# A change to a kernel

A Trainium2 kernel in raw Bass. Each change is traced through the code before it is run; then its result is given, and at the end why.

## The inputs

From the reference program:

~~~python
D_MODEL = 1024
BATCH = 1
SEQ = 1024
DEPTH = 1
DEC_BATCH = 8
DEC_SEQ = 1
PAST_LEN = 8192
PAGE_SIZE = 128
MIX_WIDTH = D_MODEL // 4
N_BRANCH = 4
RWKV_HEAD = 64
RWKV_HEADS = MIX_WIDTH // RWKV_HEAD
RWKV_DECAY_LORA = 32
RWKV_AAA_LORA = 32
RWKV_GATE_LORA = 64
RWKV_PROJ = 3 * MIX_WIDTH + RWKV_DECAY_LORA + RWKV_AAA_LORA + RWKV_GATE_LORA
RWKV_GN_EPS = 64e-5
POOL_WINDOWS = (2, 4, 8, 16)
POOL_GROUPS = 4
POOL_GROUP_WIDTH = MIX_WIDTH // POOL_GROUPS
POOL_HIST = 15
CONV_KERNEL = 31
CONV_HIST = CONV_KERNEL - 1
CONV_LN_EPS = 1e-5
SSM_HEAD_DIM = 64
SSM_HEADS = MIX_WIDTH // SSM_HEAD_DIM
SSM_GROUPS = 2
SSM_STATE = 128
SSM_CONV_KERNEL = 4
SSM_CONV_HIST = SSM_CONV_KERNEL - 1
SSM_CHUNK = 128
SSM_CONV_DIM = MIX_WIDTH + 2 * SSM_GROUPS * SSM_STATE
SSM_PROJ = MIX_WIDTH + SSM_CONV_DIM + SSM_HEADS
OFF_POOL = RWKV_PROJ
OFF_CONV = OFF_POOL + MIX_WIDTH
OFF_SSM = OFF_CONV + 2 * MIX_WIDTH
OFF_GATE = OFF_SSM + SSM_PROJ
IN_PROJ = OFF_GATE + N_BRANCH * D_MODEL
~~~

The reference program's inputs, by name, type and shape:

~~~text
x_prompt: float32 [1, 1024, 1024]
x_sample: float32 [8, 1, 1024]
state_rwkv_shift: float32 [1, 8, 896]
state_rwkv_wkv: float32 [1, 8, 4, 64, 64]
state_pool: float32 [1, 8, 15, 256]
state_conv: float32 [1, 8, 30, 256]
state_ssm_conv: float32 [1, 8, 3, 768]
state_ssm: float32 [1, 8, 4, 64, 128]
norm_mix_g: float32 [1, 1024]
w_in: float32 [1, 1024, 6788]
rwkv_mu: float32 [1, 896]
rwkv_w0: float32 [1, 256]
rwkv_w2: float32 [1, 32, 256]
rwkv_a0: float32 [1, 256]
rwkv_a2: float32 [1, 32, 256]
rwkv_g2: float32 [1, 64, 256]
rwkv_kk: float32 [1, 256]
rwkv_ka: float32 [1, 256]
rwkv_rk: float32 [1, 4, 64]
rwkv_ln_g: float32 [1, 256]
rwkv_ln_b: float32 [1, 256]
pool_w: float32 [1, 4, 64, 64]
pool_scale: float32 [1, 256]
conv_w: float32 [1, 31, 256]
conv_b: float32 [1, 256]
conv_ln_g: float32 [1, 256]
conv_ln_b: float32 [1, 256]
ssm_conv_w: float32 [1, 4, 768]
ssm_conv_b: float32 [1, 768]
ssm_dt_bias: float32 [1, 4]
ssm_a_log: float32 [1, 4]
ssm_d: float32 [1, 4]
ssm_norm_g: float32 [1, 256]
w_branch: float32 [1, 4, 256, 1024]
w_out: float32 [1, 1024, 1024]
norm_ffn_g: float32 [1, 1024]
moe_router_group_w: float32 [1, 1024, 4]
moe_router_group_b: float32 [1, 4]
moe_router_expert_w: float32 [1, 1024, 16]
moe_router_expert_b: float32 [1, 16]
moe_w_gate: float32 [1, 16, 1024, 256]
moe_w_up: float32 [1, 16, 1024, 256]
moe_w_down: float32 [1, 16, 256, 1024]
final_norm_g: float32 [1024]
~~~

## The kernel

This version passes the check below. Parts that the changes do not touch are left out, as marked.

~~~python
from contextlib import ExitStack
import numpy as np
import concourse.bass as bass
from concourse import mybir
F32 = mybir.dt.float32
I32 = mybir.dt.int32
ALU = mybir.AluOpType
ACT = mybir.ActivationFunctionType
AX = mybir.AxisListType.X
P = 128
D = 1024
TP = 1024
NSMP = 8
T = TP + NSMP
KT = D // P
NCH = 3
CW = T // NCH
PAD = 30
PW = PAD + T
HD = 64
RC = 64
SC = 128
NITER = TP // SC
CONVK = 31
SSMK = 4
POOLH = 15
NE = 16
NG = 4
HID = 256
BR = 4
DECAY_SCALE = float(np.exp(-0.5))
S_POOL, S_CA, S_CG, S_Z, S_XBC, S_R, S_K, S_V, S_LORA = 0, 2, 4, 6, 8, 14, 16, 18, 20
NSLOT = 21
O_POOL, O_RWKV, O_CONV, O_SSM = 0, 2, 4, 6
N_GATE0 = NSLOT
N_BR0 = N_GATE0 + BR * KT
N_OUT0 = N_BR0 + KT
N_W = N_OUT0
# ... lines 39 to 44 stand in the diff
GUC = 4
S = P // NS
NSLOTS = (2 * T + NE * (S - 1)) // S
STEPS = (NSLOTS + NS - 1) // NS
ROUND = 1.5 * 2 ** 23
NPAIR = 5
HT2 = T // 2
QT = T // 4
GUESS = [0, 4, 8, 13]
VEC = {}
_n = 0
for _name, _w in [("mu", 7), ("w0", 2), ("a0", 2), ("kkw", 2), ("ka", 2), ("rk", 2), ("ln_g", 2), ("ln_b", 2),
                  ("pool_scale", 2), ("conv_b", 2), ("conv_ln_g", 2), ("conv_ln_b", 2), ("ssm_b", 6), ("ssm_d", 2),
                  ("ssm_g", 2), ("g_mix", 8), ("conv_w", 2 * CONVK), ("ssm_w", 6 * SSMK),
                  ("dt_bias", 4), ("a_log", 4), ("r_bias", 20)]:
    VEC[_name] = (_n, _w)
    _n += _w
NVEC = _n
CST = {}
_n = 0
for _name, _w in [("ident", P), ("ones", P), ("bones", P), ("tri", P), ("m_strict_incl", 2 * RC), ("m_lev1_up", RC),
                  ("m_lev1_low", RC), ("m_lev_low", 5 * RC), ("eye64", RC), ("rcount", 2 * 16), ("rwin", 2), ("rank4", 4),
                  ("valid", NTT), ("tokv", 2 * NTT), ("count", P), ("restart", NE * NTT), ("part", 1), ("eye4", S), ("guess", NS), ("dummy", STEPS)]:
    CST[_name] = (_n, _w)
    _n += _w
NCST = _n
NORM_EPS, LN_EPS, GN_EPS = 1e-6, 1e-5, 64e-5
NSMALL_IN = 4 + 2 + 2 + 6
NSMALL_OUT = 1 + 2 + 6 + 1
LEVELS = (2, 4, 8, 16, 32)
def constants():
    c = np.zeros((P, NCST), np.float32)
    def put(name, a):
        o, w = CST[name]
        c[:a.shape[0], o:o + w] = a.reshape(a.shape[0], w)
    i = np.arange(P)
    same = (i[:, None] // RC) == (i[None, :] // RC)
    r, j = i[:, None] % RC, np.arange(RC)[None, :]
    upper = (r < j).astype(np.float32)
    incl = (r <= j).astype(np.float32)
    def level_up(b):
        return (((r // (2 * b)) == (j // (2 * b))) & ((r // b) % 2 == 0) & ((j // b) % 2 == 1)).astype(np.float32)
    def level_low(b):
        return (((r // (2 * b)) == (j // (2 * b))) & ((r // b) % 2 == 1) & ((j // b) % 2 == 0)).astype(np.float32)
    put("ident", np.eye(P))
    put("ones", np.ones((P, P)))
    put("bones", same.astype(np.float32))
    put("tri", (i[:, None] <= i[None, :]).astype(np.float32))
    put("m_strict_incl", np.stack([upper, incl], 1))
    put("m_lev1_up", -level_up(1))
    put("m_lev1_low", -level_low(1))
    put("m_lev_low", np.stack([level_low(b) for b in LEVELS], 1))
    put("eye64", r == j)
    win = np.array([[2, 8], [4, 16]])[i // HD]
    put("rcount", 1.0 / np.minimum(np.arange(16)[None, None, :] + 1, win[:, :, None]))
# ... lines 100 to 113 left out
        self.eng, self.sem, self.n = eng, sem, 0
# ... lines 115 to 118 left out
def build(nc, ins, outs):
    ctx = ExitStack()
    with ctx:
# ... lines 122 to 124 left out
        def sem(name):
            if name not in sems:
                sems[name] = ctx.enter_context(nc.semaphore(name))
            return sems[name]
# ... lines 129 to 136 left out
        wring = sb("wring", [P, 2, KT, P])
        arena = sb("arena", [P, NSLOT * PW + KT * T + 4 * TP])
        HO = NSLOT * PW
        PR = arena[:, 0:HO].rearrange("p (s w) -> p s w", s=NSLOT)
        H = arena[:, HO:HO + KT * T].rearrange("p (k t) -> p k t", k=KT)
# ... lines 142 to 150 left out
        stage = sb("stage", [P, 3, CW])
# ... lines 152 to 166 left out
        ps = ctx.enter_context(nc.psum_tensor("ps", [P, 8, 512], F32))
# ... lines 168 to 183 left out
        def chunk(c):
            return slice(c * CW, (c + 1) * CW)
        def row(slot, a=0, b=T):
# ... lines 187 to 189 left out
        def ps3(b, w=CW):
            return ps[:, b:b + 3, 0:w]
        def as3(ap):
            return ap.rearrange("p (c w) -> p c w", c=NCH)
# ... lines 194 to 196 left out
        x_t = carve(0, KT, T)
        X_PARTS = ((0, 1), (1, 2), (2, 4), (4, 6), (6, 8))
        STG = stage[:, :, :].rearrange("p a b -> p (a b)")
        RS0 = STG
        SG, AA, LL, TM = carve(0, 2, T), carve(2 * T, 2, T), carve(4 * T, 2, T), carve(6 * T, 2, T)
        PA, PB = carve(8 * T, PW), carve(8 * T + PW, PW)
        RESET = STG[:, 0:TP]
        def spare(start, *shape):
            n = int(np.prod(shape))
            assert start + n <= 6 * PW
            return arena[:, start:start + n].rearrange("p (a b c) -> p a b c", a=shape[0], b=shape[1])
        SW, W = spare(0, 2, NSMP, HD), spare(1024, 2, NSMP, HD)
        XB = [spare(2048 + 1024 * j, 2, NSMP, HD) for j in range(4)]
        W2, SH, BX = spare(0, 2, NSMP, P), spare(2048, 2, NSMP, P), spare(4096, 2, NSMP, P)
        ROWS_T = pool_w[:, 0, :]
        w_dt_flat = w_dt[:, :, :].rearrange("p a b -> p (a b)")
        DT_S, DA_S, DX_S, Y_S, ZS, SA_S = (w_dt_flat[:, 16 * j:16 * j + 16].rearrange("p (a b) -> p a b", a=2) for j in range(6))
        XSS = carve(9520, 6, NSMP)
        XSW = carve(9568, 6, NSMP, SSMK)
        CHW = carve(8 * T + 2 * PW, NSMP, CONVK)
        NL, NLB, X1, TT, U = (carve(256 * j, 4, RC) for j in range(5))
        BM, MK = carve(1280, 4, RC), carve(1792, 4, 2, RC)
        VT, BTT, KTT = (carve(2304 + 256 * j, 4, RC) for j in range(3))
        XN, SA, ST = (carve(3072 + 128 * j, 2, RC) for j in range(3))
        XC = carve(9480, 6, SC)
        HT = carve(10248, 2, P)
        ACB, EE, EA = (carve(3584 + 512 * j, 4, P) for j in range(3))
        XDT, XTE = carve(5120, 2, P), carve(5376, 2, P)
        BTOK, GM = carve(5632, 2, P), carve(5888, 2, P)
        SX, SZ = carve(6144, 6, SC), carve(6912, 2, SC)
        AT, TE, DEC = (smallv2[:, 4 * j:4 * j + 4] for j in range(3))
        HEADS = (slice(0, 64), slice(64, 128))
        def k_of(i, t, c):
            o = i * SC + c * RC
            return kk[:, t, o:o + RC]
        def b_of(i, t, c):
            o = i * SC + c * RC
            return bb[:, t, o:o + RC]
        def rkv_of(slot, i, t, c):
            o = i * SC + c * RC
            return row(slot + t, o, o + RC)
        def dt_of(t, i):
            return t[:, i:i + 1, :].rearrange("p a b -> p (a b)")
        V1, V2, V3, V4, V5 = (carve(2 * j * T, 2, T) for j in range(5))
        PAIRW = [[kk_ring(0), kk_ring(1)], [wring[:, 1, :, :], wring[:, 0, :, :]]]
        BS = [carve(4 * HT2 * j, 4, HT2) for j in range(4)]
        AS = [arena[:, HO + KT * T + 2 * TP + 512 * j:HO + KT * T + 2 * TP + 512 * (j + 1)].rearrange("p (k m) -> p k m", k=4)
              for j in range(4)]
        PQ = [row(11, QT * q, QT * q + QT) for q in range(2)]
        UQ = [row(10, QT * q, QT * q + QT) for q in range(2)]
        VQ = [row(10, QT * q + 2 * QT, QT * q + 3 * QT) for q in range(2)]
        TML = PR[:, 12:14, PAD:]
        def cols(side, q):
            return slice(side * HT2 + q * QT, side * HT2 + (q + 1) * QT)
        def pmm(t, k, q):
# ... lines 252 to 257 stand in the diff
        def bc(ap, shape):
            return ap.to_broadcast(shape)
        def mid(ap, n):
            return ap.unsqueeze(1).to_broadcast([ap.shape[0], n, ap.shape[1]])
        def last(ap, n):
            return ap.unsqueeze(len(ap.shape)).to_broadcast(list(ap.shape) + [n])
        PRF = arena
        GB = [PRF[:, S_XBC * PW:S_XBC * PW + BR * T].rearrange("p (b t) -> p b t", b=BR), carve(4 * T, BR, T)]
        GP = carve(8 * T, 2, CW)
        X2 = PRF[:, 8 * PW:8 * PW + NTT * D].rearrange("p (n d) -> p n d", n=NTT)
        WO = [PRF[:, o:o + KT * HALF].rearrange("p (k m) -> p k m", k=KT) for o in (17 * PW, HO + KT * T)]
        GAIN = wring[:, :, :, :].rearrange("p a k m -> p a (k m)")
        H2 = [carve(9024, D), carve(6956, D)]
        HF = carve(0, 2, KT, P)
        SMC, LC = carve(8 * T, HALF), carve(8 * T + HALF, 2, P)
        ORD = [NTT - 1] + list(range(NTT - 1))
        SMCS = [SMC, carve(6197, HALF)]
        TS = [arena[:, 2048 * j:2048 * (j + 1)].rearrange("p (k m) -> p k m", k=4) for j in range(4)]
        SS_ = [carve(4149 + 512 * j, 4, P) for j in range(4)]
        _c = CST["m_strict_incl"][0]
        def mm_of(t, k):
            return 13 * NPAIR + 7 * t + k + (2 if t or k > 1 else 0)
        def ev_of(t, k):
            return 12 * NPAIR + 2 + 11 * t + k
        def sum_of(t, k):
            return 4 * NPAIR + 4 + (k if t == 0 else 4 * t + 4 + k)
        P1S, U2S, VS_ = cst[:, _c:_c + HALF], joins[:, :], SMCS[1]
        w_r = carve(10048, KT, 32)
        RO = 3 * T
        LG, EX = carve(RO, NTT, 20), carve(RO + 180, NTT, 4, 4)
        q4 = [carve(RO + 324 + 36 * j, NTT, 4) for j in range(6)]
        q1 = [carve(RO + 540 + NTT * j, NTT) for j in range(7)]
        SS, RSTD = carve(RO + 603, NTT), carve(RO + 612, NTT)
        OH = carve(RO + 621, 2, NTT * NE)
        MEMB = carve(RO + 909, NTT * NE)
        V18 = 2 * NTT
        _o = RO + 1053
        NB, INC, START = (carve(_o + NE * j, NE) for j in range(3))
        POSE = carve(_o + 48, NTT * NE)
        POS, SLOT, ROW = (carve(_o + 192 + V18 * j, V18) for j in range(3))
        _o += 192 + 3 * V18
        TOT, BASE = (carve(_o + NE * NTT * j, NE * NTT) for j in range(2))
        _o += 2 * NE * NTT
        LATER, ECOL, SLT = carve(_o, NE), carve(_o + NE, 1), carve(_o + NE + 1, NSLOTS)
        _o += NE + 1 + NSLOTS
        EID, CHG = carve(_o, NSLOTS), carve(_o + NSLOTS, NSLOTS)
        _o += 2 * NSLOTS
        GS, DS = (carve(2 * D + STEPS * j, STEPS) for j in range(2))
        OS = carve(_o, V18, NSLOTS)
        OQ = carve(_o + V18 * NSLOTS, V18, S)
        IDX_T, IDX_Y = idx[:, 0:STEPS], idx[:, STEPS:2 * STEPS]
        DN = [arena[:, 2 * D * j:2 * D * (j + 1)] for j in range(NS)]
        GUW = KT * 2 * HID
        GU = [arena[:, 8 * PW + NTT * D + GUW * j:8 * PW + NTT * D + GUW * (j + 1)] for j in range(NS)]
        MO = RO + 624
        XG, XT, YO = ([carve(MO + D * (2 * q + s), D) for s in range(2)] for q in range(3))
# ... lines 314 to 316 left out
        LAST = [NTT - 1] + list(range(NTT - 1))
# ... lines 318 to 324 left out
        def _(sp):
# ... lines 326 to 329 left out
            def load(n, slot):
                sp.dma_start(wring[:, slot:slot + 1, :, :].rearrange("p a k m -> p a (k m)"),
                             ins["w_all"][:, bass.ds(n, 1), :]).then_inc(sem(f"w_in{slot}"), 16)
# ... lines 333 to 337 left out
            def load_pair(t, tiles=(0, 1)):
                for s in tiles:
                    n = 3 + 2 * t + s
                    sp.wait_ge(sem(f"w_in{n % 2}"), 16 * (n // 2))
                    sp.dma_start(PAIRW[t % 2][s].rearrange("p k m -> p (k m)").unsqueeze(1), ins["w_all"][:, bass.ds(n, 1), :]
                                 ).then_inc(sem(f"w_in{n % 2}"), 16)
            load_pair(0, (0,))
            sp.wait_ge(sem("dense"), 3)
            load(2, 0)
            load_pair(0, (1,))
            sp.wait_ge(sem("dense"), 9)
            load_pair(1)
            for t in range(2, NPAIR):
                sp.wait_ge(sem("dense"), 6 * t + 3)
                load_pair(t)
            sp.wait_ge(sem("dense"), 33)
# ... lines 354 to 357 left out
            sp.wait_ge(sem("dense"), 42)
            load(15, 1)
            for j in range(8, N_BR0 // 2 + 1):
                sp.wait_ge(sem("dense"), 6 * j - 3)
                load(2 * j, 0)
                sp.wait_ge(sem("dense"), 6 * j)
                load(2 * j + 1, 1)
            sp.wait_ge(sem("dense"), 3 * N_BR0)
# ... lines 366 to 449 left out
        def _(pe):
# ... lines 451 to 456 left out
            def half(slot, c, lo, hi, evac, loaded):
                if lo == 0 and evac is not None:
                    pe.wait_ge(sem("evac"), evac)
                if lo == 0 and c == 0:
                    pe.wait_ge(sem(f"w_in{slot}"), loaded)
                for k in range(lo, hi):
                    mm = pe.matmul(ps[:, c, 0:CW], wring[:, slot, k, :], H[:, k, chunk(c)], start=k == 0, stop=k == KT - 1)
                if hi == KT:
                    mm.then_inc(sem("dense"), 1)
            def pairs(j0, j1):
                for j in range(j0, j1):
                    for c in range(NCH):
                        half(1, c, 0, KT, 6 * j + 3 + c - 2, 16 * j + 16)
                    for c in range(NCH):
                        half(0, c, 0, KT, 6 * j + 6 + c - 2, 16 * j + 32)
            pe.wait_ge(sem("w_in0"), 16)
            for k in range(KT):
                pe.wait_ge(sem("raw_h"), k + 1)
                for c in range(NCH):
                    mm = pe.matmul(ps[:, c, 0:CW], wring[:, 0, k, :], H[:, k, chunk(c)], start=k == 0, stop=k == KT - 1)
                    if k == KT - 1:
                        mm.then_inc(sem("dense"), 1)
            pe.wait_ge(sem("w_in1"), 16)
            for k in range(KT):
                for c in range(NCH):
                    mm = pe.matmul(ps[:, 3 + c, 0:CW], wring[:, 1, k, :], H[:, k, chunk(c)], start=k == 0, stop=k == KT - 1)
                    if k == KT - 1:
                        mm.then_inc(sem("dense"), 1)
                    elif c == NCH - 1:
# ... lines 486 to 490 left out
            for k in range(KT):
                pe.wait_ge(sem("h_ready"), k + 2)
                for c in range(NCH):
                    if k == 0:
                        pe.wait_ge(sem("evac"), c + 1)
                    mm = pe.matmul(ps[:, c, 0:CW], wring[:, 0, k, :], H[:, k, chunk(c)], start=k == 0, stop=k == KT - 1)
                    if k == KT - 1:
                        mm.then_inc(sem("dense"), 1)
            def pair_tiles(t):
                wa, wb = PAIRW[t % 2]
                left = (wa[:, 0:4, :], wa[:, 4:8, :], AS[1], AS[0], AS[3], AS[2], wb[:, 4:8, :])
                right = ((H[:, 0:4, :], 0), (H[:, 4:8, :], 0), (BS[1], None), (BS[0], None), (H[:, 4:8, :], 1), (BS[2], None), (BS[3], None))
# ... lines 503 to 507 left out
                for k in range(7):
                    for q in range(2):
                        g = 14 * t + 2 * k + q
                        if g < 6:
                            pe.wait_ge(sem("evac"), min(9, 7 + g))
                        else:
# ... lines 514 to 516 left out
                            elif q0 and k0 in (4, 6):
                                pe.wait_ge(sem("evac"), 6 * t0 + (12 if k0 == 4 else 15))
# ... lines 519 to 528 left out
                        if (k, q) == (6, 1):
                            mm.then_inc(sem("dense"), 6)
# ... lines 531 to 534 left out
            def tile13(c, lo, hi):
                half(1, c, lo, hi, 6 * 6 + 3 + c - 2, 16 * 6 + 16)
            tile13(0, 0, KT)
            for t in range(2):
# ... lines 539 to 541 left out
                for c in range(NCH):
                    mm = pe.matmul(ps[:, 3 + c, 0:CW], bones, TML[:, t, chunk(c)], start=True, stop=True)
# ... lines 544 to 547 left out
            for n in range(4):
                lo, t = 32 * (n // 2), n % 2
                if n:
                    pe.wait_ge(sem("lora_ev"), n)
                for c in range(NCH):
                    mm = pe.matmul(ps[:, 3 + c, 0:CW], lora_w[lo:lo + 32, t * P:(t + 1) * P],
                                   PR[lo:lo + 32, S_LORA, PAD + c * CW:PAD + (c + 1) * CW], start=True, stop=True)
                mm.then_inc(sem("lora_mm"), 1)
                if n < 3:
                    tile13(1 + n // 2, (4, 6, 0)[n], (6, 8, 2)[n])
            tile13(2, 2, KT)
            for c in range(NCH):
                half(0, c, 0, KT, 6 * 6 + 6 + c - 2, 16 * 6 + 32)
            pairs(7, 10)
            for c in range(NCH):
                for s in range(2):
                    for g in range(4):
                        mm = pe.matmul(ps[32 * g:32 * g + 32, 3 + c, 0:CW], w_dt[:, 2 * g + s, :], H[:, 2 * g + s, chunk(c)],
                                       start=s == 0, stop=s == 1)
                        if s == 1 and c == NCH - 1:
                            mm.then_inc(sem("dt_mm"), 1)
            early = [(NSLOT + g, c) for g in range(G_PRE) for c in range(NCH)]
            def early_gates(k):
                for _ in range(k):
                    n, c = early.pop(0)
                    half(n % 2, c, 0, KT, 3 * n + c - 2, 16 * (n // 2 + 1))
            pe.wait_ge(sem("lora_ev"), 4)
            for t in range(2):
                pe.wait_ge(sem("rk_prod"), t + 1)
                if t == 0:
                    pe.wait_ge(sem("dt_ev"), 1)
                if t == 1:
                    pe.wait_ge(sem("rw_pre"), 1)
                for c in range(NCH):
                    mm = pe.matmul(ps[:, 3 + c, 0:CW], bones, TM[:, t, chunk(c)], start=True, stop=True)
                mm.then_inc(sem("head_sum"), 1)
            for n in range(9):
                m = P if n < 8 else NSMP
                mm = pe.matmul(ps[0:m, 6, 4 * n:4 * n + 4], STG[:, n * P:n * P + m], cc("eye4", 0, 4), start=True, stop=True)
            mm.then_inc(sem("dt_mm"), 1)
            early_gates(1)
            pe.wait_ge(sem("pool_diff"), 2)
            for t in range(2):
                pe.wait_ge(sem("rw_pre"), 2) if t == 0 else pe.wait_ge(sem("pool_ev"), 1)
                for c in range(NCH):
                    mm = pe.matmul(ps[:, 3 + c, 0:CW], pool_w[:, t, :], row(S_POOL + t, c * CW, (c + 1) * CW), start=True, stop=True)
                mm.then_inc(sem("pool_mm"), 1)
                early_gates(1)
            pe.wait_ge(sem("ssm_h"), 3)
            pe.wait_ge(sem("pre_act"), 4)
            pe.wait_ge(sem("dt_step"), 3)
            pe.transpose(ps[:, 7, 0:P], smp_x[:, 1:9, :, :].rearrange("p a b c -> p (a b c)"), ident)
            for hh in range(4):
                for q, src in enumerate((dt_t, da_t)):
                    mm = pe.matmul(ps[:, 7, 256 + (q * 4 + hh) * 8:256 + (q * 4 + hh) * 8 + 8], bc(src[0:NSMP, 8, hh:hh + 1], [NSMP, P]),
                                   ident[0:NSMP, 0:NSMP], start=True, stop=True)
# ... lines 604 to 619 stand in the diff
                    return mm_
                def crossed(dst, left, right, start=True, stop=True):
                    for h in range(2):
                        mm_ = pe.matmul(dst[HEADS[1 - h], :], left[HEADS[h], :], right[HEADS[h], :], start=start, stop=stop)
                    return mm_
                def at(t, c):
                    return 2 * t + c
                def cols64(j):
                    return slice(j * RC, (j + 1) * RC)
                eye64 = cc("eye64")
                pairs_tc = [(t, c) for c in range(2) for t in range(2)]
                homes = (blocks, crossed)
                if i:
                    pe.wait_ge(sem("ssm_fin"), 2 * i)
                else:
                    pe.wait_ge(sem("pool_ev"), 2)
                for t, c in pairs_tc:
                    homes[t](ps[:, 6 + t, cols64(c)], k_of(i, t, c), b_of(i, t, c))
                for t, c in pairs_tc:
                    mm = homes[t](ps[:, 6 + t, cols64(2 + c)], b_of(i, t, c), k_of(i, t, c))
                mm.then_inc(sem("prod"), 1)
                for t, c in pairs_tc:
                    mm = blocks(ps[:, 3, cols64(at(t, c))], k_of(i, t, c), b_of(i, t, c))
                mm.then_inc(sem("prod"), 1)
                for t, c in pairs_tc:
                    mm = blocks(ps[:, 4, cols64(at(t, c))], b_of(i, t, c), rkv_of(S_R, i, t, c))
                mm.then_inc(sem("prod"), 1)
                for t, c in pairs_tc:
                    blocks(ps[:, 5, cols64(2 * at(t, c))], rkv_of(S_K, i, t, c), k_of(i, t, c))
                    mm = blocks(ps[:, 5, cols64(2 * at(t, c) + 1)], rkv_of(S_K, i, t, c), rkv_of(S_R, i, t, c))
                mm.then_inc(sem("prod"), 1)
                filler(3)
                for n, src in enumerate((lambda t, c: rkv_of(S_V, i, t, c), lambda t, c: b_of(i, t, c),
                                         lambda t, c: rkv_of(S_K, i, t, c))):
                    pe.wait_ge(sem("lev"), 9 * i + n + 1)
                    for t, c in pairs_tc:
                        mm = blocks(ps[:, 3 + n, cols64(at(t, c))], src(t, c), eye64)
                    mm.then_inc(sem("prod"), 1)
                filler(2)
                for l in range(5):
                    pe.wait_ge(sem("lev"), 9 * i + l + 4)
                    for t, c in pairs_tc:
                        mm = homes[t](ps[:, 6 + t, cols64(c)], NLB[:, at(t, c), :], U[:, at(t, c), :])
                    mm.then_inc(sem("x1"), 1)
                    filler(1)
                    pe.wait_ge(sem("chain_c"), 9 * i + l + 5)
                    for t, c in pairs_tc:
                        mm = homes[t](ps[:, 6 + t, cols64(2 + c)], TT[:, at(t, c), :], X1[:, at(t, c), :])
                    mm.then_inc(sem("du"), 1)
                    if l < 4:
                        pe.wait_ge(sem("chain_c"), 9 * i + 2)
                        for t, c in pairs_tc:
                            mm = blocks(ps[:, 3, cols64(at(t, c))], X1[:, at(t, c), :], TT[:, at(t, c), :])
                        mm.then_inc(sem("inv_mm"), 1)
                    filler(2)
# ... lines 675 to 727 left out
                for g in range(2):
                    for left, right in ((XDT, EE), (HT, EA)):
                        for h in range(2):
                            mm = pe.matmul(ps[HEADS[h], 7, g * P:(g + 1) * P], left[:, g, HEADS[h]], right[:, 2 * g + h, :],
# ... lines 732 to 736 left out
                filler(FILLS)
            pe.wait_ge(sem("ssm_fin"), 2 * NITER)
            pe.wait_ge(sem("y_ev"), 2 * NITER)
            g0 = BR * KT - G_POST
            pe.wait_ge(sem("evac"), 3 * (NSLOT + g0))
            def late_gates(g):
                n = NSLOT + g
                pe.wait_ge(sem(f"w_in{n % 2}"), 16 * (n // 2 + 1))
                for c in range(NCH):
                    m = 3 * (g - g0) + c
                    if m >= 2:
                        pe.wait_ge(sem("evac"), 3 * (NSLOT + g0) + m - 1)
                    for k in range(KT):
                        mm = pe.matmul(ps[:, 6 + m % 2, 0:CW], wring[:, n % 2, k, :], H[:, k, chunk(c)], start=k == 0,
                                       stop=k == KT - 1)
                    mm.then_inc(sem("dense"), 1)
            pe.wait_ge(sem("spill_moved"), 32)
            for t in range(2):
                for c in range(NCH):
                    mm = pe.matmul(ps[:, 3 * t + c, 0:CW], bones, row(S_R + t, c * CW, (c + 1) * CW), start=True, stop=True)
                mm.then_inc(sem("br_sum"), 1)
            pe.wait_ge(sem("br_ctr"), 1)
            for c in range(NCH):
                for t in range(2):
                    mm = pe.matmul(ps[:, c, 0:CW], ones, row(S_CG + t, c * CW, (c + 1) * CW), start=t == 0, stop=t == 1)
            mm.then_inc(sem("br_sum"), 1)
            late_gates(g0)
            pe.wait_ge(sem("br_ctr"), 2)
            pe.wait_ge(sem("br_sq"), 2)
            for c in range(NCH):
                for t in range(2):
                    mm = pe.matmul(ps[:, 3 + c, 0:CW], ones, V5[:, t, chunk(c)], start=t == 0, stop=t == 1)
# ... lines 769 to 771 left out
            for t in range(2):
                if t == 1:
                    pe.wait_ge(sem("br_var"), 1)
                for c in range(NCH):
                    mm = pe.matmul(ps[:, 3 * t + c, 0:CW], bones, V2[:, t, chunk(c)], start=True, stop=True)
                mm.then_inc(sem("br_sum"), 1)
            late_gates(g0 + 1)
            pe.wait_ge(sem("br_sq"), 6)
            pe.wait_ge(sem("br_var"), 2)
            for c in range(NCH):
                for t in range(2):
                    mm = pe.matmul(ps[:, c, 0:CW], ones, V4[:, t, chunk(c)], start=t == 0, stop=t == 1)
            mm.then_inc(sem("br_sum"), 1)
            for t in range(2):
                pe.wait_ge(sem("br_var"), 3 + t)
                for c in range(NCH):
                    mm = pe.matmul(ps[:, 3 - 3 * t + c, 0:CW], lora_w[64:128, t * P:(t + 1) * P],
                                   PR[64:128, S_LORA, PAD + c * CW:PAD + (c + 1) * CW], start=True, stop=True)
                mm.then_inc(sem("br_sum"), 1)
            late_gates(g0 + 2)
            late_gates(g0 + 3)
            pe.wait_ge(sem("br_ready"), 4)
            for dt in range(KT):
                n = N_BR0 + dt
                pe.wait_ge(sem(f"w_in{n % 2}"), 16 * (n // 2 + 1))
                for b in range(BR):
                    for c in range(NCH):
# ... lines 799 to 801 left out
                        for k in range(2):
                            mm = pe.matmul(ps[:, m % 6, 0:CW], wring[:, n % 2, 2 * b + k, :],
                                           row(2 * b + k, c * CW, (c + 1) * CW), start=k == 0, stop=k == 1)
# ... lines 805 to 832 left out
            def sample_parts(h):
                for s in range(2):
                    for g in range(4):
                        mm = pe.matmul(ps[32 * g:32 * g + 32, 4 + h, :], H[:, 2 * g + s, T - 32:T], WO[h][:, 2 * g + s, :],
# ... lines 837 to 847 left out
            for t in range(4):
                a, b = (H[:, :, (2 * t + s) * P:(2 * t + s + 1) * P] for s in range(2))
# ... lines 850 to 969 left out
        def _(act):
# ... lines 971 to 983 left out
            def evac(n, m, lo=0, hi=NCH):
                for c in range(lo, hi):
                    act.wait_ge(sem("dense"), m + c + 1)
                    act.wait_ge(sem("small_in"), 16 * NSMALL_IN)
                    A(PR[:, bass.ds(n, 1), PAD + c * CW:PAD + (c + 1) * CW], ps[:, c, 0:CW].unsqueeze(1), ACT.Copy
                      ).then_inc(sem("evac"), 1)
            act.wait_ge(sem("evac"), 6)
            evac(S_R + 2, 6)
# ... lines 992 to 1000 left out
            for t in range(2):
                A(TML[:, t, :], row(S_K + t), ACT.Square, scale=v("kkw", t)).then_inc(sem("lora_act"), 1)
            for t in range(2):
                act.wait_ge(sem("evac"), 39)
                A(row(S_CG + t), row(S_CG + t), ACT.Sigmoid).then_inc(sem("lora_act"), 1)
            for n in range(4):
                act.wait_ge(sem("lora_mm"), n + 1)
                dst, b = ((SG, "w0"), (AA, "a0"))[n // 2]
                A(as3(dst[:, n % 2, :]), ps3(3), ACT.Sigmoid, bias=v(b, n % 2)).then_inc(sem("lora_ev"), 1)
            evac(6, 39, 0, 2)
            act.wait_ge(sem("k_ss"), 2)
            for t in range(2):
                A(LL[:, t, :], LL[:, t, :], ACT.Ln).then_inc(sem("logs"), 1)
            for t in range(2):
                roots[0] += 1
                act.wait_ge(sem("logs"), roots[0])
                A(LL[:, t, :], LL[:, t, :], ACT.Exp, scale=-0.5).then_inc(sem("roots"), 1)
            evac(6, 39, 2, 3)
            evac(7, 42)
            for j in range(7, 10):
                evac(2 * j - 6, 6 * j + 3)
                evac(2 * j - 5, 6 * j + 6)
            act.wait_ge(sem("dt_mm"), 4)
            act.wait_ge(sem("c_ready"), 2)
            A(stage[:, :, :], ps3(3), ACT.Copy).then_inc(sem("dt_ev"), 1)
            def gate_tile(g, bank=lambda c: c):
                for c in range(NCH):
                    act.wait_ge(sem("dense"), 3 * (NSLOT + g) + c + 1)
                    act.wait_ge(sem(f"gate_out{c}"), 16 * (g + 1))
                    A(stage[:, c, :], ps[:, bank(c), 0:CW], ACT.Sigmoid).then_inc(sem("evac"), 1)
            act.wait_ge(sem("ssm_h"), 2)
            A(XSS, XS, ACT.Sigmoid).then_inc(sem("pre_act"), 1)
            act.wait_ge(sem("evac"), 3 * NSLOT)
            A(ZS, PR[:, S_Z:S_Z + 2, PAD + TP:PAD + T], ACT.Sigmoid).then_inc(sem("pre_act"), 1)
            A(smallv[:, 0:4], v("a_log", 0, 4), ACT.Exp).then_inc(sem("pre_act"), 1)
            for t in range(2):
                act.wait_ge(sem("c_ready"), t + 1)
                act.wait_ge(sem("rw_pre"), 2)
                A(TM[:, t, 0:TP], LL[:, t, 0:TP], ACT.Exp, scale=-DECAY_SCALE).then_inc(sem("dec_act"), 1)
            A(smp[:, 5, :, :], smp[:, 5, :, :], ACT.Exp, scale=-DECAY_SCALE).then_inc(sem("pre_act"), 1)
            for t in range(2):
                act.wait_ge(sem("rw_pre"), t + 3)
                A(SG[:, t, 0:TP], SG[:, t, 0:TP], ACT.Exp, scale=-DECAY_SCALE).then_inc(sem("dec_act"), 1)
                A(AA[:, t, 0:TP], LL[:, t, 0:TP], ACT.Exp, scale=DECAY_SCALE).then_inc(sem("dec_act"), 1)
            act.wait_ge(sem("dt_step"), 2)
            A(da_t[:, :, :], da_t[:, :, :], ACT.Exp).then_inc(sem("pre_act"), 1)
            act.wait_ge(sem("pre_act"), 5)
            A(da_t[:, :, :], da_t[:, :, :], ACT.Ln, bias=1.0).then_inc(sem("pre_act"), 1)
            def gate_chunk(g, c):
                act.wait_ge(sem("dense"), 3 * (NSLOT + g) + c + 1)
                act.wait_ge(sem(f"gate_out{c}"), 16 * (g + 1))
                A(stage[:, c, :], ps[:, c, 0:CW], ACT.Sigmoid).then_inc(sem("evac"), 1)
            act.wait_ge(sem("dt_mm"), 5)
            for t in range(2):
                gate_chunk(0, t)
# ... lines 1056 to 1069 stand in the diff
                for n, dst in enumerate((VT, BTT, KTT)):
                    act.wait_ge(sem("prod"), 7 * i + n + 5)
                    A(dst.rearrange("p a b -> p (a b)"), ps[:, 3 + n, 0:4 * RC], ACT.Copy).then_inc(sem("chain_c"), 1)
                filler(2)
                for l in range(5):
                    act.wait_ge(sem("x1"), 5 * i + l + 1)
                    A(X1.rearrange("p (t c) b -> p t (c b)", t=2), ps[:, 6:8, 0:2 * RC], ACT.Copy).then_inc(sem("chain_c"), 1)
                    filler(3)
                for c2 in range(2):
                    filler(4)
                    act.wait_ge(sem("yy"), 2 * i + c2 + 1)
                    o = i * SC + c2 * RC
                    A(rows(S_R, 2, o, o + RC), ps[:, 6:8, 0:RC], ACT.Copy).then_inc(sem("y_ev"), 1)
                    filler(1)
                act.wait_ge(sem("xc_raw"), i + 1)
                A(SX, XC, ACT.Sigmoid).then_inc(sem("sx"), 1)
                A(SZ, PR[:, S_Z:S_Z + 2, bass.ds(i * SC + PAD, SC)], ACT.Sigmoid).then_inc(sem("sx"), 1)
                filler(1)
                act.wait_ge(sem("s1"), 4 * i + 1)
                A(ACB.rearrange("p a b -> p (a b)"), ps[:, 3, :], ACT.Copy).then_inc(sem("acb"), 1)
                act.wait_ge(sem("s1"), 4 * i + 4)
                A(BTOK.rearrange("p a b -> p (a b)"), ps[:, 6, 0:2 * P], ACT.Copy).then_inc(sem("btok"), 1)
                act.wait_ge(sem("acb"), i + 1)
                A(EA, ACB, ACT.Exp).then_inc(sem("ea"), 1)
                act.wait_ge(sem("seg"), i + 1)
                A(EE, EE, ACT.Exp).then_inc(sem("ea"), 1)
                A(TE, TE, ACT.Exp).then_inc(sem("ea"), 1)
                if i == 0:
                    act.wait_ge(sem("dt_step"), 4)
                    A(DA_S, DA_S, ACT.Exp).then_inc(sem("pre_act"), 1)
                filler(FILLS)
            gate_chunk(0, 2)
            for i in range(0, NITER):
                turn(i)
            act.wait_ge(sem("st_out"), 32)
            for t in range(2):
                A(V5[:, t, :], row(S_Z + t), ACT.Square).then_inc(sem("br_sq"), 1)
            for t in range(2):
                act.wait_ge(sem("br_ctr"), t + 1)
                A(V2[:, t, :], V1[:, t, :], ACT.Square).then_inc(sem("br_sq"), 1)
            for t in range(2):
                act.wait_ge(sem("br_ctr"), t + 3)
                A(V4[:, t, :], V3[:, t, :], ACT.Square).then_inc(sem("br_sq"), 1)
            g0 = BR * KT - G_POST
            def late_gates(g):
                gate_tile(g, lambda c: 6 + (3 * (g - g0) + c) % 2)
            late_gates(g0)
            act.wait_ge(sem("br_var"), 1)
            inverse_root(V5[:, 0, :], V5[:, 0, :])
            for t in range(2):
                act.wait_ge(sem("br_var"), t + 2)
                inverse_root(V2[:, t, :], V2[:, t, :])
            late_gates(g0 + 1)
            act.wait_ge(sem("br_var"), 4)
            inverse_root(V4[:, 0, :], V4[:, 0, :])
# ... lines 1125 to 1127 left out
            late_gates(g0 + 2)
            late_gates(g0 + 3)
# ... lines 1130 to 1219 left out
        def _(dve):
# ... lines 1221 to 1229 left out
            for q, (a, b) in enumerate(X_PARTS):
                dve.wait_ge(sem(f"rows_in{q}"), 16)
                for k in range(a, b):
                    ts(H[:, k, :], x_t[:, k, :], v("g_mix", k), None, MUL).then_inc(sem("raw_h"), 1)
# ... lines 1234 to 1241 left out
            def scaled_evac(n, b):
                for c in range(NCH):
                    dve.wait_ge(sem("dense"), 3 * n + c + 1)
                    tt(row(S_R + n, c * CW, (c + 1) * CW), ps[:, b + c, 0:CW], RS0[:, chunk(c)], MUL).then_inc(sem("evac"), 1)
            scaled_evac(0, 0)
            dve.wait_ge(sem("raw_h"), KT)
            for k in range(KT):
                if k < KT - 1:
                    dve.wait_ge(sem("raw_mm"), k + 1)
                else:
                    dve.wait_ge(sem("dense"), 6)
                tt(H[:, k, :], H[:, k, :], RS0, MUL).then_inc(sem("h_ready"), 1)
# ... lines 1254 to 1269 left out
            def pair_add(t, k, dst, left, q, after=None):
                if (k, q) == (6, 1):
                    dve.wait_ge(sem("dense"), 6 * t + 15)
# ... lines 1273 to 1277 left out
                if q and k in (4, 6):
                    ins_.then_inc(sem("evac"), 3)
# ... lines 1280 to 1286 left out
            def pair_joins(t, between=()):
                between = list(between)
                na, nb = (S_R + 3 + 2 * t, S_R + 4 + 2 * t) if t < 2 else (2 * t - 4, 2 * t - 3)
                def pause():
                    if between:
                        lerp(between.pop(0))
# ... lines 1293 to 1319 left out
            weight_sum_in(0, H[:, 0:4, HT2:T], H[:, 0:4, 0:HT2])
            weight_sum_in(1, H[:, 4:8, HT2:T], BS[0])
            weight_sum_in(2, H[:, 4:8, HT2:T], H[:, 0:4, HT2:T])
            weight_sum_in(3, H[:, 4:8, 0:HT2], BS[1])
            pair_joins(0)
            pair_joins(1)
            dve.wait_ge(sem("evac"), 21)
# ... lines 1327 to 1368 left out
            dve.wait_ge(sem("evac"), 3 * NSLOT)
# ... lines 1370 to 1374 left out
            tt(XS, XS, last(v("ssm_b", 0, 6), NSMP), ADD).then_inc(sem("ssm_h"), 1)
# ... lines 1376 to 1415 left out
            def sample_step(i, l):
# ... lines 1417 to 1425 left out
                elif (i, l) == (1, 3):
                    link(tt(W, XB[2], last(SA_S, HD), MUL))
                elif (i, l) == (1, 4):
                    link(tt(SW, SW, W, SUB))
                elif (i, l) == (2, 0):
                    tt(W, XB[3], last(smp[:, 2, :, :], HD), MUL).then_inc(sem("smp_step"), 1)
# ... lines 1432 to 1440 left out
                elif i == 3 and l < 2:
# ... lines 1442 to 1444 left out
                    link(tt(SH[:, l, :, :], SH[:, l, :, :], last(DA_S[:, l, :], P), MUL))
                elif i == 3 and l < 4:
# ... lines 1447 to 1449 left out
                    tt(W2[:, l - 2, :, :], BX[:, l - 2, :, :], last(DX_S[:, l - 2, :], P), MUL).then_inc(sem("smp_step"), 1)
# ... lines 1451 to 1467 left out
            for i in range(0, NITER):
# ... lines 1469 to 1501 left out
                for c2 in range(2):
# ... lines 1503 to 1507 left out
                    tt(ST, ps[:, 4:6, 2 * RC:3 * RC], last(pc[:, :, 2 * i + c2], RC), MUL
# ... lines 1509 to 1520 left out
                link(tt(XDT.rearrange("p a (b c) -> p (a b) c", b=2), ps[:, 5, 0:2 * P].rearrange("p (a b) -> p a b", a=4),
                        last(dt_of(dt_t, i), HD), MUL))
# ... lines 1523 to 1529 left out
                tt(XTE.rearrange("p a (b c) -> p (a b) c", b=2), XDT.rearrange("p a (b c) -> p (a b) c", b=2), last(TE, HD), MUL
# ... lines 1531 to 1577 left out
            for dt in range(KT):
# ... lines 1579 to 1581 left out
                for b in range(BR):
                    for c in range(NCH):
                        m = 12 * dt + 3 * b + c
                        dve.wait_ge(sem("up_mm"), m + 1)
                        dst = H[:, dt, chunk(c)]
                        gate = GB[dt % 2][:, b, chunk(c)]
                        if b == 0:
                            tt(dst, ps[:, m % 6, 0:CW], gate, MUL).then_inc(sem("up_ev"), 1)
                        else:
                            tt(GP[:, m % 2, :], ps[:, m % 6, 0:CW], gate, MUL).then_inc(sem("up_ev"), 1)
# ... lines 1592 to 1610 left out
            def row_sums(t):
                a, b = (H[:, :, (2 * t + s) * P:(2 * t + s + 1) * P] for s in range(2))
# ... lines 1613 to 1675 left out
            def first_max(dst, val, top, tmp, mx):
                link(nc.vector.tensor_reduce(top, val, AX, MAX))
                link(tt(tmp, val, last(top, 4), EQ))
                link(tt(tmp, tmp, rank, MUL))
                link(nc.vector.tensor_reduce(mx, tmp, AX, MAX))
                link(tt(dst, tmp, last(mx, 4), EQ))
            first_max(q4[0], GL, q1[0], q4[1], q1[1])
            tt(q4[2], GL, last(q1[0], 4), SUB).then_inc(sem("r_pre"), 1)
            link(tt(EX, EL, last(q4[0], 4), MUL))
# ... lines 1685 to 1689 left out
            link(tt(q4[0], q4[0], last(cc("valid"), 4), MUL))
            for c, choice in enumerate((q4[4], q4[5])):
                ins_ = tt(OH[:, c, :].rearrange("p (n g k) -> p n g k", n=NTT, g=4), last(q4[0], 4),
# ... lines 1693 to 1717 left out
            link(tt(BASE.rearrange("p (e n) -> p e n", e=NE), BASE.rearrange("p (e n) -> p e n", e=NE), last(START, NTT), ADD))
# ... lines 1719 to 1733 left out
            link(tt(OQ, last(ROW, S), mid(cc("count", 0, S), V18), EQ))
            link(tt(OQ, OQ, last(cc("tokv"), S), MUL))
            for c in range(2):
                tt(OS[:, c * NTT:(c + 1) * NTT, :], last(SLOT[:, c * NTT:(c + 1) * NTT], NSLOTS), mid(cc("count", 0, NSLOTS), NTT), EQ
# ... lines 1738 to 1784 left out
        def _(pool):
# ... lines 1786 to 1796 left out
            pool.wait_ge(sem("evac"), 6)
            link(nc.gpsimd.memset(RESET, 1.0))
            nc.gpsimd.memset(RESET[:, 0:TP:RC], 0.0).then_inc(sem("pads"), 1)
            pool.wait_ge(sem("evac"), 27)
# ... lines 1801 to 1847 left out
            def gate_store(g):
                for c in range(NCH):
                    pool.wait_ge(sem("evac"), 3 * (NSLOT + g) + c + 1)
                    pool.dma_start(gate_scratch[:, g:g + 1, chunk(c)], stage[:, c:c + 1, :]).then_inc(sem(f"gate_out{c}"), 16)
# ... lines 1852 to 1899 left out
            def turn(i):
                g0 = G_PRE + sum(G_TURNS[:i])
                for j in range(G_TURNS[i]):
                    gate_store(g0 + j)
# ... lines 1904 to 1908 left out
            for i in range(0, NITER):
                turn(i)
            pool.wait_ge(sem("ssm_fin"), 2 * NITER)
# ... lines 1912 to 1914 left out
            for dt in range(KT):
# ... lines 1916 to 1921 left out
                for c in range(NCH):
# ... lines 1923 to 1966 left out
def pack(I):
# ... lines 1968 to 1972 left out
    w_in = A["w_in"][0]
# ... lines 1974 to 1979 left out
    gate = w_in[:, off_gate:].reshape(D, BR, KT, P)[:, [1, 0, 2, 3]].transpose(0, 2, 1, 3).reshape(D, -1)
    br = A["w_branch"][0][[1, 0, 2, 3]].reshape(BR, 2, P, KT, P).transpose(2, 3, 0, 1, 4).reshape(P, KT, KT, P)
    w_all = np.concatenate([tiles(w_in[:, :off_dt]), tiles(gate), br], 1).reshape(P, N_W, KT * P)
# ... lines 1983 to 2005 left out
    out = {
        "x_t": fm(x), "w_all": w_all, "vec": vec, "cst": constants(),
        "lora_w": np.concatenate([A["rwkv_w2"][0], A["rwkv_a2"][0], A["rwkv_g2"][0]], 0), "pool_w": pool_w,
        "w_dt": np.concatenate([w_in[:, off_dt:off_gate], np.zeros((D, 28), np.float32)], 1).reshape(KT, P, 32).transpose(1, 0, 2),
# ... lines 2010 to 2045 left out
~~~

## The check

Each version is built for the chip and then run in the instruction-level simulator with its race detector on. The run must end, and the outputs must be finite and agree with the reference within bounds. A version can fail by a data race, a semaphore race, a deadlock, NaN or inf, wrong values, a read of memory that it has not written, or a refusal by the build. The simulator fills memory that was never written with NaN and refuses most reads of bytes that still belong to an earlier tile.

## Change 1, to the kernel above

~~~diff
--- before.py
+++ after.py
@@ -39,6 +39,7 @@
 G_PRE, G_POST = 1, 4
 G_TURNS = [4, 4, 4, 3, 3, 3, 3, 3]
 FILLS = 36
+LAG = KT + 1
 NTT = (T + P - 1) // P
 HALF = D // 2
 NS = 4
@@ -252,6 +253,10 @@
             return 13 * t + 2 * k + q + 1
         def pev(t, i):
             return 12 * t + i - (1 if i > 8 else 0)
+        def units_by(i, asked):
+            first, last = (NCH * KT * sum(G_TURNS[:j]) for j in (i, i + 1))
+            last += LAG if i == NITER - 1 else 0
+            return first + min(asked, FILLS) * (last - first) // FILLS
         def psum(t, i):
             return i if t == 0 else 4 + 4 * t + i
         block = ctx.enter_context(nc.Block())
@@ -604,16 +609,31 @@
             mm.then_inc(sem("dt_bc"), 1)
             pe.wait_ge(sem("pre_done"), 1)
             pe.wait_ge(sem("dt_step"), 4)
+            gate_k = [(NSLOT + g, c, k) for g in range(G_PRE, G_PRE + sum(G_TURNS)) for c in range(NCH) for k in range(KT)]
+            units_done = [0]
+            def gate_unit(u):
+                if u < len(gate_k):
+                    n, c, k = gate_k[u]
+                    if k == 0:
+                        pe.wait_ge(sem("evac"), 3 * n + c - 2)
+                    if k == 0 and c == 0:
+                        pe.wait_ge(sem(f"w_in{n % 2}"), 16 * (n // 2 + 1))
+                    for h in range(2):
+                        pe.matmul(ps[HEADS[h], c, 0:CW], wring[0:RC, n % 2, k, HEADS[h]], H[0:RC, k, chunk(c)], start=k == 0, stop=False)
+                if u >= LAG:
+                    n, c, k = gate_k[u - LAG]
+                    for h in range(2):
+                        mm_ = pe.matmul(ps[HEADS[h], c, 0:CW], wring[RC:P, n % 2, k, HEADS[h]], H[RC:P, k, chunk(c)], start=False,
+                                        stop=k == KT - 1)
+                    if k == KT - 1:
+                        mm_.then_inc(sem("dense"), 1)
             for i in range(NITER):
-                g0 = G_PRE + sum(G_TURNS[:i])
-                fill = [(g0 + j, c, q) for j in range(G_TURNS[i]) for c in range(NCH) for q in range(4)]
-                n_fill, asked = len(fill), [0]
+                asked = [0]
                 def filler(k):
                     asked[0] += k
-                    while fill and n_fill - len(fill) < asked[0] * n_fill // FILLS:
-                        g, c, q = fill.pop(0)
-                        n = NSLOT + g
-                        half(n % 2, c, 2 * q, 2 * q + 2, 3 * n + c - 2, 16 * (n // 2 + 1))
+                    while units_done[0] < units_by(i, asked[0]):
+                        gate_unit(units_done[0])
+                        units_done[0] += 1
                 def blocks(dst, left, right, start=True, stop=True):
                     for h in HEADS:
                         mm_ = pe.matmul(dst[h, :], left[h, :], right[h, :], start=start, stop=stop)
@@ -1056,14 +1076,14 @@
                 act.wait_ge(sem("pool_mm"), t + 1)
                 A(as3(row(S_POOL + t)), ps3(3), ACT.Copy, scale=v("pool_scale", t)).then_inc(sem("pool_ev"), 1)
             act.wait_ge(sem("pre_done"), 1)
+            gate_chunks = list(range(NCH * sum(G_TURNS)))
             def turn(i):
-                g0 = G_PRE + sum(G_TURNS[:i])
-                fill = [(g0 + j, c) for j in range(G_TURNS[i]) for c in range(NCH)]
-                n_fill, asked = 4 * len(fill), [0]
+                asked = [0]
                 def filler(k):
                     asked[0] += k
-                    while fill and n_fill // 4 - len(fill) < asked[0] * n_fill // FILLS // 4:
-                        gate_chunk(*fill.pop(0))
+                    while gate_chunks and units_by(i, asked[0]) >= KT * (gate_chunks[0] + 1) + LAG:
+                        m = gate_chunks.pop(0)
+                        gate_chunk(G_PRE + m // NCH, m % NCH)
                 act.wait_ge(sem("prod"), 7 * i + 1)
                 A(NL.rearrange("p (t c) b -> p t (c b)", t=2), ps[:, 6:8, 0:2 * RC], ACT.Copy).then_inc(sem("chain_c"), 1)
                 filler(3)
~~~

### Trace

1. Hunks, in order.
 - `LAG = KT + 1` = 9.
 - `units_by(i, asked)`: shared count of filler units, 24 per gate tile, with 9 more in the last turn.
 - PE: the quarter fills become `gate_unit(u)`. Each unit issues two matmuls on rows 0:64 of chunk k-tile `u`, and two on rows 64:128 of `u - LAG`. It touches PSUM banks 0 to 2, `wring`, `H`, and semaphores `evac`, `w_in0/1`, `dense`.
 - ACT: `fill` per turn becomes the global list `gate_chunks`, released by `units_by(...) >= KT*(m+1)+LAG`. It touches `stage`, `dense`, `gate_out`, `evac`.

2. Totals. `sum(G_TURNS)` = 4+4+4+3·5 = 27, so there are 81 chunks and 648 left units. `units_by(7, 36)` = 576+72+9 = 657. Unit 656 issues right part 647, the last. G_PRE + 27 + G_POST = 32 = BR*KT. Every chunk gets 8 left and 8 right parts. In `units_by`, `first` and `last` are locals, so the helper `last` is not harmed. The turn boundaries join: `first` of turn i+1 equals `last` of turn i.

3. Arithmetic. For one chunk, h=0 writes partitions 0:64 from weight columns 0:64, and h=1 writes 64:128 from columns 64:128, with `H[0:RC]` moving. The right part adds rows 64:128. The sum over both is the old K=128 product. `start=k == 0` stands only on the left part. By the Trainium skill's PSUM page, it clears the bank over the quadrants that matmul writes: h=0 clears quadrants 0 and 1, h=1 clears 2 and 3. Neither clears the other. Right parts carry `start=False` and come after all eight left ones, so they accumulate. Width is CW = 344 ≤ 512, one bank. Operands start at partition 0 or 64, and outputs likewise, which are legal tile positions; left operand and moving operand share their partitions.

4. Do different row tiles meet in one bank? The PSUM page warns that two TensorE writes from different row tiles into one bank × quadrant collide if simultaneous. Let u = 8m+k. The left part writes bank m mod 3. The right part belongs to chunk m-1 for k ≥ 1 and m-2 for k = 0. Unit 8: left chunk 1, bank 1; no right part. Unit 9: left bank 1, right chunk 0, bank 0. Unit 16: left chunk 2, bank 2; right is part 7 of chunk 0, bank 0. Unit 24: left chunk 3, bank 0; right is part 15, chunk 1, bank 1. The last units, 648 to 656, have right parts only. Banks within a unit always differ.

5. Neighbouring units, same bank. The last left write to chunk m is unit 8m+7, the first right write is unit 8m+9. Between them stand, for every chunk but the last, the left pairs of units 8m+8 and 8m+9, on the same row tile and column tiles as the earlier left writes. Matmuls start and complete in program order by the TensorE page, so the right write starts only after the 8m+9 left pair has started; that pair follows the whole 8m+8 pair through row tile 0, behind the 8m+7 pair. The overlap window is therefore passed. With a lag of 8 only one such pair would stand between. No semaphore orders these two, so this rests on queue order and distance.

6. Reuse of a bank. The last right write of chunk m is unit 8m+16; the next left write to that bank is unit 8m+24. Before it stands `pe.wait_ge(sem("evac"), 3 * n + c - 2)`. For n=22, c=0 the value is 64, which is gate 0 chunk 0 (3·21+1). So ACT's read is finished first. ACT reads after `dense`, incremented by the h=1 right matmul with k=7; earlier ones complete first. Other turn matmuls use banks 3 to 7 where shown. No bank conflict with ACT.

7. Weights. Tile n reads its slot until its last right part, 9 units into tile n+1. The loads wait `dense` 6j-3 and 6j, which count full tiles: slot 0 is reloaded for tile 22 after `dense` 63 (tile 20), slot 1 for tile 23 after 66 (tile 21). `dense` now counts only after right parts, so right reads are covered. The tile finishes at relative unit 32 and the slot is needed at 48, so the PE has issued the increment before it waits for `w_in`. No cycle.

8. Release on ACT. Chunk m ends with unit 8m+16, thus 8m+17 units issued, the same as `KT*(m+1)+LAG`. For the first chunk that is 17 units, asked 7 in turn 0 (7·96//36 = 18). For chunk 40, the value 337 falls in turn 3 (first = 288, 2 per ask), asked 25. For chunk 80, 657, asked 36 in turn 7. Both sides compute the same function.

9. Can PE wait for an evacuation that ACT has not reached? Chunk m needs chunk m-3, released at 8m-7 units, while PE waits at 8m+1. The slack falls from two chunks to one. PE asks 3, 5, then 6/8, 9/11, ... 18/20; ACT asks 3, 5, 8, 11, ... 20, 24, 25, 29, 30, 31. At PE's ask 6 the `x1` increment is already issued, so ACT may run to 8. At PE's ask 8, ACT has X1 and is at 8. ACT is never behind. In a four-gate turn the last bank start, relative unit 88, needs ACT at 81 units, asked 31, which ACT reaches before waiting on `s1`. In a three-gate turn unit 64 needs 57, asked 29. At a turn's first unit the release is at 89 (or 65) units, asked 34 (33), inside ACT's `filler(FILLS)` of the turn before.

10. Can ACT wait for a `dense` that PE reaches only with ACT's help? Release asks in a four-gate turn are 1, 4, 7, 10, 13, 16, 19, 22, 25, 28, 31, 34; in a three-gate turn 1, 5, ... 29, 33. Up to 20, PE reaches each ask needing only what ACT issued before. From 24 on, PE's asks stand in lines 675 to 727, left out. The old release asks, 24, 27, 30, 33 and 24, 28, 32, show PE gets at least that far at the same places; 25, 29 and 31 are not shown. This stays open.

11. Pool. `gate_store(g)` waits `evac` per chunk. The last two chunks of turn 0 (10 and 11: 97 and 105 > 96) are now evacuated in turn 1, so Pool's turn 0 ends later. ACT's wait on `gate_out{c}` for gate g needs only the store of g-1, whose evacuation ACT did before. Whether lines 1904 to 1908 hold work that turn i needs cannot be told. After the loop, PE waits `evac` 3·(NSLOT+28) before `late_gates`; the last of these evacuations ACT performs in turn 7.

12. Weighing. Sums, flags, banks, slot reuse and release counts agree in the printed lines. The riskiest access is the right write to chunk m's bank after the left writes, closed by `if u >= LAG` with LAG = 9 and the in-order queue. The remaining risk is a wait cycle in the unseen asks past 24 or in Pool's unseen lines, and a detector that wants a semaphore between row tiles. The forecast is a pass.

Verdict before the run: it passes the check (chance of passing: 74 in 100).

### Result

The version failed with a data race.

~~~text
PsumBankConflict: PSUM bank conflict (core 0): PE WRITE(ps) and the earlier PE WRITE(ps) both use PSUM bank 0, partitions 0-31, and nothing orders them: the earlier instruction is PE instruction #706 and engine PE is only synchronized with PE instructions through #691. PSUM collision: two Tensor Engine matmuls from different row tiles (stationary operands at SBUF partitions 0 and 64, tiling mode 64x64) write the same PSUM bank quadrant (partitions 0-63 and 0-63) without ordering. The PE array runs different row tiles of one tiling mode concurrently; on trn2 this is NRT error 1004 (PSUM_COLLISION) at 4 or more fp32 columns per matmul and silently wrong sums at 1-2 columns.
Prior Instruction I-7753 :  PE Matmult out=[dt.float32@ps_set:[[4096, 64], [1, 344]]] in=[dt.float32@arena_set+29526:[[34654, 64], [1, 344]], dt.float32@wring_set+896:[[2048, 64], [1, 64]]] start_tensor_calc=False stop_tensor_calc=False tile_size=(64, 64) tile_position=(0, 0) 
Current Instruction I-7787 :  PE Matmult out=[dt.float32@ps_set:[[4096, 64], [1, 344]]] in=[dt.float32@arena_set+2240158:[[34654, 64], [1, 344]], dt.float32@wring_set+131072:[[2048, 64], [1, 64]]] start_tensor_calc=False stop_tensor_calc=False tile_size=(64, 64) tile_position=(64, 0) 
Prior Instruction Traceback:
  File 
~~~

## Trying a fix

Step 5 names this pair but wrongly calls it closed. I-7753 (#706) is left part k = 7, `wring` +896; I-7787 is right part k = 0, `wring` +131072, partition 64. Both write bank 0; PE is synchronized through #691 only. The right part needs a wait on the left part's completion.

~~~diff
--- before.py
+++ after.py
@@ -620,7 +620,11 @@
                         pe.wait_ge(sem(f"w_in{n % 2}"), 16 * (n // 2 + 1))
                     for h in range(2):
-                        pe.matmul(ps[HEADS[h], c, 0:CW], wring[0:RC, n % 2, k, HEADS[h]], H[0:RC, k, chunk(c)], start=k == 0, stop=False)
+                        mm_ = pe.matmul(ps[HEADS[h], c, 0:CW], wring[0:RC, n % 2, k, HEADS[h]], H[0:RC, k, chunk(c)], start=k == 0, stop=False)
+                    if k == KT - 1:
+                        mm_.then_inc(sem("gate_left"), 1)
                 if u >= LAG:
                     n, c, k = gate_k[u - LAG]
+                    if k == 0:
+                        pe.wait_ge(sem("gate_left"), (u - LAG) // KT + 1)
                     for h in range(2):
                         mm_ = pe.matmul(ps[HEADS[h], c, 0:CW], wring[RC:P, n % 2, k, HEADS[h]], H[RC:P, k, chunk(c)], start=False,
~~~

Chunk m's last left matmul raises `gate_left` to m + 1 in unit 8m+7; unit 8m+9 waits for it before the first right write. The next increment follows in unit 8m+15, so the wait neither races nor blocks on later work. Bank reuse stays ordered through `dense` and `evac`. One more semaphore is taken from an unseen total, and the left-out filler asks and Pool lines could still hide a wait cycle. A pass is likely. Chance of passing: 84 in 100.

The patched version passed the check.

The run confirms that waiting on `gate_left` gives the order the check asked for, and that no wait cycle or second fault shows in the simulator; the patched version was not run on a chip. The patch cures the fault: each of the 81 chunks now has its left writes complete before its first right write. It keeps the split and `LAG`.

## Why change 1 failed

The rule is in the Trainium skill's PSUM page and in the message: different row tiles must not access one bank and quadrant at once, and software must synchronise them. Queue position is not completion. Before the change, `half` used `wring[:, slot, k, :]` over all 128 partitions, so a chunk had one row tile and queue order was enough.

An actual overlap on a chip would be error 1004 at 344 columns. Whether the matmuls queued between always keep the pair apart was not run on a chip, so harm there is unclear.

The trace in hindsight. Step 5 listed the right pair, admitted "No semaphore orders these two", and still closed with "The overlap window is therefore passed". It took in-order start plus two intervening left pairs as proof that the earlier write had drained. The PSUM page cited in step 4 asks for synchronization between row tiles, and `if u >= LAG:` followed directly by the right matmul shows none. The waits in `gate_unit` are on `evac` and `w_in`, both at k=0 of a left part. The one that falls between the pair, in unit 8, asks for `evac` 65, an evacuation of the gate tile before, and so says nothing of the left writes in question. Step 5 also left out what else stands between the reported pair: `filler(3)` ends with unit 7 in turn 0, so three waits on `lev` and 24 matmuls into banks 3 to 5 come before unit 8. What raises `lev` is in left-out lines, but the message's "through #691" shows that none of these waits covers #706. The missing wait inside `gate_unit` was visible before the run. Step 12 repeated the error by naming LAG and the queue as the closing line, and left the detector as a residual risk.

The reverse reuse in step 6 holds: the `evac` wait (64 for n=22, c=0) follows `dense`. The counts in steps 2, 4, 7 and 8 recount correctly. Steps 9 and 10 give figures for a three-gate turn that are wrong for turn 7, which has 81 units and not 72: its release asks are 1, 4, 8, 12, 15, 19, 22, 26, 29, 33 and 36, and 57 units are reached at ask 26. This slip has no part in the failure. The questions left open in steps 10 and 11 did not stop the patched version in the simulator.

To carry over. When matmuls from different row tiles of one tiling mode write the same PSUM bank and quadrant, look for a wait or an explicit drain between the last write of one row tile and the first of the other that shows, directly or through another engine, that the earlier write has completed; intervening matmuls or a lag in the queue do not count as that order.
